# A change to a kernel

A Trainium2 kernel in raw Bass. Each change is traced through the code before it is run; then its result is given, and at the end why.

## The inputs

From the reference program:

~~~python
D_MODEL = 1024
BATCH = 1
SEQ = 256
DEPTH = 2
N_EVEN = (DEPTH + 1) // 2
N_ODD = DEPTH // 2
DN_ALPHA = (2.0 * DEPTH) ** 0.25
DN_BETA = (8.0 * DEPTH) ** -0.25
LN_EPS = 1e-5
NEG = -1e30
Q_BLOCK = 128
GM_WIDTH = D_MODEL // 2
GM_GROUPS = 4
GM_GROUP_DIM = GM_WIDTH // GM_GROUPS
GM_CHUNK = 128
MLA_HEADS = 8
MLA_NOPE = 64
MLA_ROPE = 32
MLA_V = 64
MLA_Q_RANK = D_MODEL // 4
MLA_KV_RANK = D_MODEL // 8
ROPE_BASE = 10000.0
AB_IN = 2 * GM_WIDTH + MLA_Q_RANK + MLA_KV_RANK + MLA_ROPE
AB_MIX = GM_WIDTH + MLA_HEADS * MLA_V
AB_SPLITS = (GM_WIDTH, 2 * GM_WIDTH, 2 * GM_WIDTH + MLA_Q_RANK,
             2 * GM_WIDTH + MLA_Q_RANK + MLA_KV_RANK)
NSA_HEADS = 16
NSA_GROUPS = 2
NSA_HPG = NSA_HEADS // NSA_GROUPS
NSA_DH = 64
NSA_CMP_LEN = 32
NSA_CMP_STRIDE = 16
NSA_CMP_HIDDEN = 256
NSA_SEL_LEN = 64
NSA_TOPK = 8
NSA_SEL_QBLOCK = 64
NSA_WINDOW = 512
NSA_BRANCHES = 3
NSA_KV = NSA_GROUPS * NSA_DH
C_MIX = NSA_HEADS * NSA_DH
NSA_FORCE = 1e4
MOE_GROUPS = 4
TOP_K = 2
def setup_inputs(seed=0):
    out = dict(first_inputs(seed))
    for name, value in second_inputs(seed + 1).items():
        if name != "x":
            out[name + "_2"] = value
    return out
def setup_inputs(seed=0):
    import zlib
    import numpy as np
    out = dict(_drawn_inputs(seed))
    spreads = {}
    factors = {'ab_gm_ln_b': 3.218,
     'ab_mla_q_norm': 4.335,
     'c_gate_b': 2.726,
     'mlstm_b_i_2': 45.608,
     'mlstm_norm_w_2': 3.019,
     'norm_xattn_w_2': 8.0,
     'norm_mem_w_2': 3.113,
     'norm_final_w_2': 8.411}
    for name, (base, spread) in spreads.items():
        noise = np.random.default_rng([zlib.crc32(name.encode()), seed]).standard_normal(out[name].shape)
        drawn = base * np.exp(spread * noise) if base else spread * noise
        out[name] = __import__('jax').numpy.asarray(drawn.astype(out[name].dtype))
    for name, factor in factors.items():
        out[name] = (out[name] * factor).astype(out[name].dtype)
    return out
~~~

## The kernel

This version passes the check below. Parts that the changes do not touch are left out, as marked.

~~~python
import math
from contextlib import ExitStack
import numpy as np
import concourse.bass as bass
from concourse import mybir
F32 = mybir.dt.float32
F32R = mybir.dt.float32r
I32 = mybir.dt.int32
U32 = mybir.dt.uint32
ALU = mybir.AluOpType
ACT = mybir.ActivationFunctionType
AX_X = mybir.AxisListType.X
P = 128
TOK = 256
TT = TOK // P
D = 1024
KD = D // P
SLOT = 2048
RING = 9
HIGHS = 3
# ... lines 21 to 26 left out
    def __init__(self, sem):
        self.sem, self.count, self.base = sem, 0, 0
# ... lines 29 to 37 left out
    def __init__(self, core):
        self.nc = core.nc
        self.buf, self.lows = core.sb_twice("weight_ring", [P, RING, SLOT])
        self.spare, self.highs = core.sb_twice("weights_high", [P, HIGHS, SLOT])
        self.full = [core.new_sem(f"weights_full_{i}") for i in range(RING)]
        self.used = core.new_sem("weights_used")
        self.high_ready, self.split_ready = core.new_sem("high_parts_ready"), core.new_sem("weights_split")
        self.loaded = [0] * RING
        self.tiles = 0
        self.split_tiles = []
        self.plan = []
    def view(self, n, kt, cols):
        return self.buf[:, n % RING, 0:kt * cols].rearrange("p (k n) -> p k n", k=kt)
    def low(self, n, kt, cols):
        return self.lows[:, n % RING, 0:kt * cols].rearrange("p (k n) -> p k n", k=kt)
    def high(self, s, kt, cols):
        return self.highs[:, s % HIGHS, 0:kt * cols].rearrange("p (k n) -> p k n", k=kt)
# ... lines 55 to 68 left out
    def __init__(self, ring, n, kt, cols, landed, s):
        self.ring, self.n, self.landed, self.s = ring, n, landed, s
        self.split_by = set()
        self.whole = ring.view(n, kt, cols)
        if s is not None:
            self.high, self.low = ring.high(s, kt, cols), ring.low(n, kt, cols)
# ... lines 75 to 94 left out
class Core:
    def __init__(self, nc, ctx):
        self.nc, self.ctx = nc, ctx
        self.signals = {}
        self.order = []
        self.ended = 0
        self.own_products = 0
        self.names = {}
    def sb(self, name, shape, dt=F32, ctx=None):
        times = self.names[name] = self.names.get(name, 0) + 1
        return (ctx or self.ctx).enter_context(
            self.nc.sbuf_tensor(name if times == 1 else f"{name}_{times}", shape, dt))
# ... lines 107 to 111 left out
    def new_sem(self, name):
        return self.ctx.enter_context(self.nc.semaphore(name))
    def sig(self, name):
        if name not in self.signals:
            self.signals[name] = Signal(self.new_sem(name))
        return self.signals[name]
# ... lines 118 to 152 left out
    c.ident = c.sb("ident", [P, P])
    c.tri01 = c.sb("tri01", [P, P])
    c.ones = c.sb("ones", [P, P])
    c.S, c.S_rounded = c.sb_twice("scores", [P, 2, 8, TOK])
# ... lines 157 to 167 left out
    c.xT, xl = c.sb_twice("xT", [P, KD, TOK])
    c.spare_x, c.xh = c.sb_twice("xT_high", [P, KD, TOK])
    c.xl = xl
    c.xs = (c.xh[:, :, :], xl[:, :, :])
    c.psum = c.ctx.enter_context(nc.psum_tensor("psum", [P, 8, 512], F32))
# ... lines 173 to 192 left out
    landed = c.sig(name)
# ... lines 194 to 198 left out
    landed = c.sig("params_landed")
# ... lines 200 to 208 left out
    turned, copied = c.sig("blocks_turned"), {"act": c.sig("turned_copied_act"), "dve": c.sig("turned_copied_dve"),
                                              "both": c.sig("turned_split")}
    high = c.sig("turned_high")
# ... lines 212 to 262 left out
def norm_stage(c, items, join=True, done=None):
# ... lines 264 to 353 left out
def rms_columns(c, parts, join=True):
    nc = c.nc
    turned, high, done = c.sig("rms_turned"), c.sig("rms_high"), c.sig("rms_split")
    groups = [(j, y, dst, k, t) for j, y, dst in parts for k in (0, 4) for t in range(TT)]
    bank = lambda g: 4 * groups[g][0] + g % 4
# ... lines 359 to 384 left out
    def __init__(self, xT, w, n0, width, who, take):
        self.xT, self.w, self.n0, self.width, self.who, self.take = xT, w, n0, width, who, take
        self.split = isinstance(xT, tuple)
        self.tiles = None
# ... lines 389 to 393 left out
        self.per = next(x for x in (8, 4, 2, 1) if x <= self.kt and x * self.width <= SLOT)
        self.tiles = [c.ring.next(src[:, k:k + self.per], self.split) for k in range(0, self.kt, self.per)]
# ... lines 396 to 432 left out
    def __init__(self, fill, who, take):
        self.fill, self.who, self.take, self.tiles = fill, who, take, []
# ... lines 435 to 442 left out
    def __init__(self, who, run):
        self.who, self.run = who, run
def split(eng, name, tiles):
    for tile in tiles:
        if tile.s is not None and name not in tile.split_by:
# ... lines 448 to 465 left out
    tiles = [tile for job in jobs for tile in job.tiles] + (then() if then else [])
# ... lines 467 to 495 left out
def attention(c, batches, n, dv, q, k, v, out, scale, bias, paired=True, causal=True, gated=None, join=True, ahead=()):
    nc = c.nc
    S, PT = c.S, c.PT
    scored, scaled, maxed = c.sig("scores_ready"), c.sig("scores_scaled"), c.sig("maxima_ready")
    probs, turned, copied = c.sig("probs_ready"), c.sig("probs_turned"), c.sig("turned_probs_copied")
    pv_group, written = c.sig("pv_group_done"), c.sig("outputs_written")
# ... lines 502 to 505 left out
        blocks = [(i, s) for i in range(n) for s in range(kt)]
# ... lines 507 to 617 left out
MLA_H, MLA_NOPE, MLA_ROPE, MLA_V = 8, 64, 32, 64
MLA_QK = MLA_NOPE + MLA_ROPE
MLA_QR, MLA_KVR = 256, 128
# ... lines 621 to 628 left out
        part = c.x[:, :, n0:n0 + 512]
# ... lines 630 to 633 left out
    landed = c.sig("norm_params_landed").now()
# ... lines 635 to 656 left out
    nc, arg = c.nc, c.arg
    sb = lambda name, shape, dt=F32: c.sb("ab_" + name, shape, dt, ctx)
    half = MLA_ROPE // 2
    u, v = sb("u", [P, TT, GM_W]), sb("v", [P, TT, GM_W])
    low = sb("low", [P, TT, MLA_QR + MLA_KVR + MLA_ROPE])
# ... lines 662 to 667 left out
    freq, turns = sb("freq", [P, half]), sb("turns", [P, TT, half])
# ... lines 669 to 710 left out
        for part in (c1, c2, c3):
# ... lines 712 to 789 left out
NSA_H, NSA_G, NSA_D = 16, 2, 64
NSA_HPG = NSA_H // NSA_G
CMP_LEN, CMP_STRIDE, CMP_HID = 32, 16, 256
NCMP = TOK // CMP_STRIDE - CMP_LEN // CMP_STRIDE + 1
# ... lines 794 to 797 left out
    nc, arg = c.nc, c.arg
    sb = lambda name, shape, dt=F32: c.sb("c_" + name, shape, dt, ctx)
# ... lines 800 to 802 left out
    blocks = sb("blocks", [P, 2, CMP_LEN // 2, NSA_G, NCMP])
# ... lines 804 to 831 left out
    at = lambda i: C_MIX + i * NSA_KV
# ... lines 833 to 839 left out
    parts = (c.xh[:, :, :], input_lows[:, :, :].rearrange("p t (k s) -> p (t k) s", s=TOK))
    high = c.sig("input_high")
# ... lines 842 to 856 left out
    built, hidden, squashed, compressed = c.sig("blocks_built"), c.sig("cmp_hidden"), c.sig("cmp_squashed"), c.sig("cmp_ready")
# ... lines 858 to 947 left out
    turned, copied, out_ready, taken = c.sig("cmp_turned"), c.sig("cmp_copied"), c.sig("cmp_out"), c.sig("cmp_taken")
# ... lines 949 to 998 left out
CH = 256
def claim_stream(c, n, gate, up, down):
    ring = c.ring
    p0, s0, loaded0 = ring.tiles, len(ring.split_tiles), list(ring.loaded)
# ... lines 1003 to 1009 left out
def stream_ffn(c, n, start, then, ctx):
    nc, ring = c.nc, c.ring
    y = c.x
    squashed = c.sb("ffn_squashed", [P, 2, 2 * TOK], ctx=ctx)
    hidden, hidden_low = c.sb_twice("ffn_hidden", [P, 2, 2, TOK], ctx)
    hidden_high = c.sb("ffn_hidden_high", [P, 2, 2, TOK], F32R, ctx=ctx)
    gate_squashed, hidden_ready, added = c.sig("gate_squashed"), c.sig("hidden_ready"), c.sig("chunk_added")
    p0, loaded0, s0 = start
# ... lines 1018 to 1022 left out
        first = x - (x - p0) // RING * RING
        return loaded0[x % RING] + 16 * ((x - first) // RING + 1)
    def gate_tile(j):
        return p0 if j == 0 else p0 + 2 + 3 * (j - 1)
    def up_tile(j):
        return gate_tile(j) + 1
    def down_tile(j):
        return p0 + 2 + 3 * j + (2 if j < n - 1 else 0)
# ... lines 1031 to 1033 left out
        for tile, bank in ((gate_tile(j), 0), (up_tile(j), 2)):
# ... lines 1035 to 1048 left out
        high, low = ring.high(s0 + tile - p0, 2, D), ring.low(tile, 2, D)
# ... lines 1050 to 1057 left out
    def squash(act, j, i):
        act.wait_ge(ring.used, gate_tile(j) + 1 + 3 * U * i)
        nc.scalar.activation(squashed[:, j % 2, :], c.psum[:, j % 2, :], ACT.Silu).then_inc(gate_squashed.sem, 1)
    def combine(dve, j, i):
        dve.wait_ge(ring.used, up_tile(j) + 1 + 3 * U * i)
        dve.wait_ge(gate_squashed.sem, gate_squashed.base + j + 1 + U * i)
        h, hh, hl = (x[:, j % 2].rearrange("p m t -> p (m t)") for x in (hidden, hidden_high, hidden_low))
        nc.vector.tensor_tensor(h, squashed[:, j % 2, :], c.psum[:, 2 + j % 2, :], ALU.mult)
        dve.drain()
        nc.vector.tensor_copy(hh, h)
        dve.drain()
        nc.vector.tensor_tensor(hl, h, hh.bitcast(F32), ALU.subtract).then_inc(hidden_ready.sem, 1)
# ... lines 1070 to 1103 left out
    def steps(eng, step):
        step(0, 0)
        if loops:
            with eng.Fori(0, loops) as i:
                for j in range(FIRST, FIRST + U):
                    step(j, i)
        for j in rest:
            step(j, 0)
    @c.block.scalar
    def _(act):
        def step(j, i):
            if j + 2 < n:
                round_high(act, gate_tile(j + 2), i)
            squash(act, j + 1, i)
            if j + 2 < n:
                round_high(act, up_tile(j + 2), i)
            round_high(act, down_tile(j + 1), i)
# ... lines 1121 to 1126 left out
    def _(dve):
        def step(j, i):
            if j + 2 < n:
                leave_low(dve, gate_tile(j + 2), i)
            combine(dve, j + 1, i)
            if j + 2 < n:
                leave_low(dve, up_tile(j + 2), i)
            leave_low(dve, down_tile(j + 1), i)
            add(dve, j, i)
# ... lines 1136 to 1159 left out
class SplitExpert:
    def __init__(self, c, p0, per, chunks, xg, squashed, hidden, outT, landed, used):
        self.c, self.p0, self.per, self.chunks, self.xg, self.outT = c, p0, per, chunks, xg, outT
        self.landed, self.used = landed, used
        self.s0 = len(c.ring.split_tiles)
        assert (3 * chunks) % HIGHS == 0
        self.squashed, self.hidden = squashed, hidden
        self.wide_squashed, self.wide_hidden = squashed[:, 0], hidden[:, 0]
        parts = c.S_rounded[:, 1, :, :].rearrange("p k (a s) -> p a k s", a=2)
        self.xh, self.xl = parts[:, 0], parts[:, 1]
        flat = c.xl[:, :, :].rearrange("p k t -> p (k t)")
        self.hh, self.hl = (flat[:, a:a + 512].rearrange("p (j m s) -> p j m s", j=2, m=2) for a in (0, 512))
        self.rows = c.xT[:, :, :].rearrange("p k t -> p (k t)")[:, 1024:2048]
        self.window_low, self.turned = c.sig("window_low_ready"), c.sig("hidden_turned")
        self.hidden_high, self.hidden_low = c.sig("hidden_high_ready"), c.sig("hidden_low_ready")
        self.rows_act, self.rows_dve, self.rows_turned = c.sig("rows_taken_act"), c.sig("rows_taken_dve"), c.sig("output_turned")
        self.windowed, self.half_made = c.sig("split_window_high"), c.sig("output_half_made")
        self.base = {x: x.count for x in (self.window_low, self.turned, self.hidden_high, self.hidden_low, self.windowed,
                                          self.rows_act, self.rows_dve, self.rows_turned, self.half_made)}
    def count(self, n):
        for x in self.base:
            x.count += n * (self.chunks if x in (self.turned, self.hidden_high, self.hidden_low) else 1)
        self.c.ring.split_tiles += [self.p0 + e * self.per + q for e in range(n) for q in range(3 * self.chunks)]
    def nth(self, signal, k, i, each):
        return signal.sem, each * i + (self.base[signal] + k)
# ... lines 1185 to 1190 left out
    def parts(self, q, kt, cols):
        return self.c.ring.high(self.s0 + q, kt, cols), self.c.ring.low(self.p0 + q, kt, cols)
    def wait_split(self, pe, q, i):
        pe.wait_ge(self.c.ring.split_ready, 3 * self.chunks * i + (self.s0 + q + 1))
    def tensor(self, pe, i, wait_written, spare):
        c, nc, chunks = self.c, self.c.nc, self.chunks
        psum = c.psum
        def first(q, j, bank):
            self.wait_split(pe, q, i)
            high, low = self.parts(q, KD, CH)
            for k in range(KD):
                last = three_products(nc, psum[:, bank + j % 2, 0:CH], (self.xh[:, k, :], self.xl[:, k, :]),
                                      (high[:, k, :], low[:, k, :]), k == 0, k == KD - 1)
            last.then_inc(c.ring.used, 1)
        def turn(j):
            pe.wait_ge(*self.hidden_made(j, i))
            if j == 0:
                wait_written()
            for m in range(2):
                last = nc.tensor.transpose(psum[:, 6 + j % 2, m * P:(m + 1) * P], self.hidden[:, j % 2, 0, m * P:(m + 1) * P], c.ident[:, :])
            last.then_inc(self.turned.sem, 1)
        def third(j):
            self.wait_split(pe, self.down(j), i)
            pe.wait_ge(*self.nth(self.hidden_low, j + 1, i, chunks))
            high, low = self.parts(self.down(j), 2, D)
# ... lines 1216 to 1245 left out
    def high(self, act, q, i):
        ring = self.c.ring
        self.landed(act, self.p0 + q, i)
        before = q - HIGHS if q >= HIGHS else q - HIGHS + 3 * self.chunks - self.per
        act.wait_ge(ring.used, self.per * i + (self.p0 + before + 1))
        self.c.nc.scalar.activation(ring.high(self.s0 + q, 1, SLOT), ring.view(self.p0 + q, 1, SLOT), ACT.Copy).then_inc(ring.high_ready, 1)
    def low(self, dve, q, i):
        ring = self.c.ring
        dve.wait_ge(ring.high_ready, 3 * self.chunks * i + (self.s0 + q + 1))
        self.c.nc.vector.tensor_tensor(ring.low(self.p0 + q, 1, SLOT), ring.view(self.p0 + q, 1, SLOT),
                                       ring.high(self.s0 + q, 1, SLOT).bitcast(F32), ALU.subtract).then_inc(ring.split_ready, 1)
    EARLY = 2
    def order(self, split, squash, part, next_window, next_split):
        last = self.chunks - 1
# ... lines 1260 to 1287 left out
    def scalar(self, act, i, gate_squashed, next_window):
        c, nc = self.c, self.c.nc
        def squash(j):
            self.used(act, self.p0 + self.gate(j), i)
            nc.scalar.activation(self.squashed[:, j % 2, 0, :], c.psum[:, j % 2, 0:CH], ACT.Silu).then_inc(gate_squashed.sem, 1)
        def part(j):
# ... lines 1294 to 1299 left out
    def vector(self, dve, i, o, wait_squashed, hidden_ready, written, next_window):
        c, nc = self.c, self.c.nc
        def combine(j):
            self.used(dve, self.p0 + self.up(j), i)
            wait_squashed(j)
            nc.vector.tensor_tensor(self.hidden[:, j % 2, 0, :], self.squashed[:, j % 2, 0, :], c.psum[:, 2 + j % 2, 0:CH], ALU.mult).then_inc(hidden_ready.sem, 1)
        def part(j):
# ... lines 1307 to 1315 left out
    def wide_tensor(self, pe, i, xw, hidden_ready, written, full, spare):
        c, nc, chunks = self.c, self.c.nc, self.chunks
        psum, ring = c.psum, c.ring
        body = RING // 3
        assert (chunks - 2) % body == 0
        base = chunks * i + hidden_ready.base + 1
        def two(j, turn):
            pe.wait_ge(hidden_ready.sem, body * turn + (base + j))
            for q, bank in ((self.gate(j), 0), (self.up(j), 2)):
                sem, count = full(self.p0 + self.per * i + q)
                pe.wait_ge(sem, 16 * turn + count)
                wt = ring.view(self.p0 + q, KD, CH)
# ... lines 1328 to 1332 left out
        def third(j, turn, q):
            pe.wait_ge(hidden_ready.sem, body * turn + (base + j + 1))
            if j == 0:
                pe.wait_ge(written.sem, written.base + 1 + i)
            sem, count = full(self.p0 + self.per * i + q)
            pe.wait_ge(sem, 16 * turn + count)
            wt = ring.view(self.p0 + q, 2, D)
# ... lines 1340 to 1344 left out
            last.then_inc(ring.used, 1 + (spare if j == chunks - 1 else 0))
        pe.wait_ge(*self.nth(self.hidden_high, chunks, i, chunks))
        pe.wait_ge(*self.nth(self.hidden_low, chunks, i, chunks))
        pe.drain().then_inc(self.turned.sem, chunks)
# ... lines 1349 to 1358 left out
    def wide_scalar(self, act, i, o, xw, gate_squashed, next_window):
        c, nc, chunks = self.c, self.c.nc, self.chunks
        nc.scalar.activation(xw, self.xg[:, :, bass.ds(o, TOK)], ACT.Copy).then_inc(self.hidden_high.sem, chunks)
        act.drain().then_inc(self.rows_act.sem, 1)
        act.drain().then_inc(c.ring.high_ready, 3 * chunks - self.EARLY)
        for j in range(chunks):
            self.used(act, self.p0 + self.gate(j), i)
            nc.scalar.activation(self.wide_squashed, self.halves(0), ACT.Silu).then_inc(gate_squashed.sem, 1)
# ... lines 1367 to 1370 left out
    def wide_vector(self, dve, i, o, wait_squashed, hidden_ready, written, next_window):
        c, nc, chunks = self.c, self.c.nc, self.chunks
        self.wait_split(dve, self.EARLY - 1, i)
        for q in range(self.EARLY):
            high, low = self.parts(q, 1, SLOT)
# ... lines 1376 to 1378 left out
        dve.drain().then_inc(c.ring.split_ready, 3 * chunks - self.EARLY)
        for j in range(chunks):
            self.used(dve, self.p0 + (self.up(j) if j == 0 else max(self.up(j), self.down(j - 1))), i)
            wait_squashed(j)
            nc.vector.tensor_tensor(self.wide_hidden, self.wide_squashed, self.halves(2), ALU.mult).then_inc(hidden_ready.sem, 1)
        self.used(dve, self.p0 + self.down(chunks - 1), i)
        nc.vector.tensor_copy(self.outT[:, :, bass.ds(o, TOK)],
                              c.psum[:, 4:8, :].rearrange("p b (m t) -> p (b m) t", m=2)).then_inc(written.sem, 1)
        if next_window:
            self.low(dve, 0, i + 1)
            next_window()
            self.low(dve, 1, i + 1)
# ... lines 1391 to 1403 stand in the diff
    slot = sb("slot", [P, TT, 2])
    cnt_i, off_i = sb("cnt_i", [1, n], I32), sb("off_i", [1, n], I32)
    flat = outT[:, :, :].rearrange("p k s -> p (k s)")
    G = flat[:, 2048:3072].rearrange("p (t s) -> p t s", t=TT)
    GW = flat[:, 3072:4096].rearrange("p (t s) -> p t s", t=TT)
# ... lines 1409 to 1414 stand in the diff
    gathered, padded = c.sig("rows_gathered"), c.sig("gather_copied")
    @c.block.gpsimd
    def _(pool):
        nc.gpsimd.iota(iota_i, pattern=[[1, SLOTS]], base=0, channel_multiplier=0).then_inc(*iotas.up())
        nc.gpsimd.memset(xg[:, :, SLOTS:], 0.0)
# ... lines 1420 to 1425 stand in the diff
        c.dve(nc.vector.tensor_copy(cnt[:, :], c.psum[:, 2, 0:n]))
        c.dve(nc.vector.tensor_tensor_scan(ends[:, :], c.ones[:, 0:n], cnt[:, :], 0.0, ALU.mult, ALU.add))
        c.dve(nc.vector.tensor_tensor(off[:, :], ends[:, :], cnt[:, :], ALU.subtract))
        nc.vector.tensor_copy(cnt_i[:, :], cnt[0:1, :])
        nc.vector.tensor_copy(off_i[:, :], off[0:1, :])
# ... lines 1431 to 1446 left out
    def _(pe):
        pe.wait_ge(*joined.at(1))
        nc.tensor.matmul(c.psum[:, 0, 0:n], c.tri01[:, :], member[:, 0, :], start=True, stop=True)
        nc.tensor.matmul(c.psum[:, 1, 0:n], c.ones[:, :], member[:, 0, :], start=True, stop=False)
        nc.tensor.matmul(c.psum[:, 1, 0:n], c.tri01[:, :], member[:, 1, :], start=False, stop=True)
        for t in range(TT):
            last = nc.tensor.matmul(c.psum[:, 2, 0:n], c.ones[:, :], member[:, t, :], start=(t == 0), stop=(t == TT - 1))
        last.then_inc(*ranked.up())
# ... lines 1455 to 1461 stand in the diff
        for k in range(0, KD, 2):
            dve.wait_ge(*gathered.at(k + 1))
            nc.vector.tensor_copy(xg[:, k, 0:SLOTS], c.psum[:, k, :])
    @c.block.scalar
    def _(act):
        for k in range(1, KD, 2):
            act.wait_ge(*gathered.at(k + 1))
            nc.scalar.activation(xg[:, k, 0:SLOTS], c.psum[:, k, :], ACT.Copy)
# ... lines 1470 to 1480 stand in the diff
    p0 = ring.tiles
    loaded0 = list(ring.loaded)
    turns = (n - 3) // unroll if ahead else n // unroll
    loop_end = turns * unroll
    ring.plan.append(("experts", p0, n, chunks, unroll, turns, per, gate, up, down))
    ring.tiles += n * per
    def gate_tile(x, j=0):
        if ahead:
            return p0 if x == 0 else p0 + 2 + 3 * (x - 1)
        return p0 + x * per + (0 if j == 0 else 2 + 3 * (j - 1))
    def down_tile(x, j=0):
        if ahead:
            return p0 + 2 + 3 * x + (2 if x < n - 1 else 0)
        return p0 + x * per + 2 + 3 * j + (2 if j < chunks - 1 else 0)
# ... lines 1495 to 1501 left out
    def landed(pe, tile, i):
        q = tile % RING
        sem, count = full(tile)
        pe.wait_ge(sem, turn_loads[q] * i + count)
    def used(eng, tile, i):
        eng.wait_ge(ring.used, (per * unroll) * i + (tile + 1))
    def nth(signal, k, i, step):
        return signal.sem, step * i + (signal.base + 1 + k)
    def by_width(eng, x, i, body):
        e = x + unroll * i
        count = eng.value_load(cnt_i[0:1, bass.ds(e, 1)], min_val=0, max_val=TOK)
        with eng.If(count < narrow + 1):
            body(narrow)
        with eng.Else():
# ... lines 1516 to 1619 stand in the diff
        def _(pe):
            for e in range(n):
                by_width(pe, 0, e, lambda w: way.tensor(pe, e, lambda: pe.wait_ge(*nth(written, e, 0, 0)), spare) if w == narrow
                         else way.wide_tensor(pe, e, wide_x, hidden_ready, written, full, spare))
        @c.block.scalar
# ... lines 1625 to 1635 left out
        def _(dve):
            nc.vector.memset(outT[:, 0, 0:1], 0.0).then_inc(written.sem, 1)
            nc.vector.memset(hidden[:, 0, 0, 0:1], 0.0).then_inc(hidden_ready.sem, 1)
# ... lines 1639 to 1642 left out
            way.low(dve, 1, 0)
            for e in range(n):
                here, o = o, offset(dve, 0, e + 1) if e + 1 < n else None
                following = None if o is None else (lambda: way.window_rest(dve, e + 1, o))
                squash_wait = lambda j: dve.wait_ge(*nth(gate_squashed, e * chunks + j, 0, 0))
# ... lines 1648 to 1662 stand in the diff
                         ("act", "dve")[h]) for s in range(SLOTS // P) for h in range(2)])
    mixed = c.sig("experts_mixed")
    if meanwhile is not None:
        meanwhile()
    @c.block.tensor
# ... lines 1668 to 1682 left out
def route_hier(c, layer, ctx):
    nc, arg = c.nc, c.arg
    sb = lambda name, shape, dt=F32: c.sb(f"r{layer}_" + name, shape, dt, ctx)
# ... lines 1686 to 1699 left out
    def _(pool):
        nc.gpsimd.iota(iota_i[:, :], pattern=[[1, 8]], base=0, channel_multiplier=0).then_inc(*iotas.up())
# ... lines 1702 to 1705 left out
    def _(dve):
# ... lines 1707 to 1720 left out
        nc.vector.tensor_tensor(es[:, :, :], es[:, :, :], red[:, :, :].broadcast_to([P, TT, MOE_E]), ALU.subtract).then_inc(*centred.up())
# ... lines 1722 to 1749 left out
    c.join()
    return oh, pw
def hier_moe(c, layer, meanwhile):
    nc, arg = c.nc, c.arg
    with ExitStack() as ctx:
# ... lines 1755 to 1763 stand in the diff
ML_W, CF_W, FX_W = ML_H * ML_D, D // 4, FX_H * FX_D
ML_K, CF_K = 4, 31
Z_V, Z_O, Z_IF, Z_GLU = 2 * ML_W, 3 * ML_W, 4 * ML_W, 4 * ML_W + 2 * ML_H
Z_FQ = Z_GLU + 2 * CF_W
Z_FF = Z_FQ + 3 * FX_W
# ... lines 1769 to 1780 left out
    assert [(x.n0, x.width) for x in jobs] == [(x.n0, x.width) for x in claims]
    for job, other in zip(jobs, claims):
        job.tiles, job.kt, job.per, job.ready = other.tiles, other.kt, other.per, other.ready
def hybrid_buffers(c, layer, ctx):
    arg = c.arg
    sb = lambda name, shape, dt=F32: c.sb(f"h{layer}_" + name, shape, dt, ctx)
    NT = 2 * ML_W // P
    flat, at = c.S[:, :, :, :].rearrange("p a b t -> p (a b t)"), 0
# ... lines 1789 to 1816 left out
def hybrid_mixer(c, layer, cat, buffers, claims, ahead):
# ... lines 1818 to 1830 left out
    step, convolved = c.sig("conv_step"), c.sig("convolved")
# ... lines 1832 to 1984 left out
def cross_attention(c, layer, before, after):
    nc, arg = c.nc, c.arg
    with ExitStack() as ctx:
        sb = lambda name, shape, dt=F32: c.sb(f"x{layer}_" + name, shape, dt, ctx)
        rows, mem = sb("rows", [P, TT, D]), sb("mem", [P, TT, D])
# ... lines 1990 to 2018 left out
def claim_dense_ffn(c):
    cols = lambda v: (lambda j: v.rearrange("(k p) (c f) -> c p k f", p=P, f=CH)[bass.ds(j, 1)].rearrange("a p k f -> (a p) k f"))
    rows = lambda v: (lambda j: v.rearrange("(c k p) n -> c p k n", p=P, k=2)[bass.ds(j, 1)].rearrange("a p k f -> (a p) k f"))
# ... lines 2022 to 2226 left out
~~~

## The check

Each version is built for the chip and then run in the instruction-level simulator with its race detector on. The run must end, and the outputs must be finite and agree with the reference within bounds. A version can fail by a data race, a semaphore race, a deadlock, NaN or inf, wrong values, a read of memory that it has not written, or a refusal by the build. The simulator fills memory that was never written with NaN and refuses most reads of bytes that still belong to an earlier tile.

## Change 1, to the kernel above

~~~diff
--- before.py
+++ after.py
@@ -1391,13 +1391,252 @@
     def halves(self, bank):
         return self.c.psum[:, bank, :].rearrange("p (m t) -> p m t", m=2)
 SLOTS = 2 * TOK
+class SmallExperts:
+    W = 64
+    def __init__(self, c, p0, n, unroll, xg, outT, twice, tiles, landed, used, cnt, off):
+        self.c, self.p0, self.n, self.unroll, self.xg, self.outT, self.twice = c, p0, n, unroll, xg, outT, twice
+        self.gate_tile, self.down_tile = tiles
+        self.landed, self.used, self.cnt, self.off = landed, used, cnt, off
+        self.s0 = len(c.ring.split_tiles)
+        assert 2 * unroll % HIGHS == 0 and unroll % 2 == 0
+        self.x = c.S_rounded[:, 0, :, :].rearrange("p k t -> p (k t)").rearrange("p (b k s) -> p b k s", b=2, k=KD)
+        self.wide_x = c.S[:, 1, :, :]
+        flat = c.xT[:, :, :].rearrange("p k t -> p (k t)")
+        self.rows = flat[:, 0:1024].rearrange("p (b f) -> p b f", b=2)
+        self.wide_hidden = flat[:, 1024:2048].rearrange("p (b m t) -> p b m t", b=2, m=2)
+        spare = c.spare_x[:, :, :].rearrange("p k t -> p (k t)")
+        self.hidden = spare[:, 0:512].rearrange("p (b m s) -> p b m s", b=2, m=2)
+        self.squashed = spare[:, 512:640].rearrange("p (m s) -> p m s", m=2)
+        self.wide_squashed = spare[:, 1024:1536].rearrange("p (m t) -> p m t", m=2)
+        self.windowed, self.window_low = c.sig("small_window_high"), c.sig("small_window_low")
+        self.gate_made, self.rows_taken, self.turned = c.sig("small_gate_made"), c.sig("small_rows_taken"), c.sig("small_turned")
+        self.squash_done, self.hidden_ready, self.written = c.sig("small_squashed"), c.sig("small_hidden"), c.sig("small_written")
+        self.each = {self.windowed: 1, self.window_low: 1, self.gate_made: 1, self.rows_taken: 1, self.turned: 1,
+                     self.squash_done: 2, self.hidden_ready: 2, self.written: 1}
+        self.base = {x: x.count for x in self.each}
+    def count(self):
+        for x, each in self.each.items():
+            x.count += each * self.n
+        for x in range(self.n):
+            self.c.ring.split_tiles += [self.gate_tile(x), self.gate_tile(x) + 1]
+    def of(self, signal, x, i, part=None):
+        each = self.each[signal]
+        return signal.sem, each * self.unroll * i + (self.base[signal] + each * x + (each if part is None else part))
+    def parts(self, x, a):
+        tile = self.gate_tile(x) + a
+        return self.c.ring.high(self.s0 + 2 * x + a, KD, CH), self.c.ring.low(tile, KD, CH)
+    def by_width(self, eng, x, i, small, wide):
+        count = eng.value_load(self.cnt[0:1, bass.ds(x + self.unroll * i, 1)], min_val=0, max_val=TOK)
+        with eng.If(count < self.W + 1):
+            small()
+        with eng.Else():
+            wide()
+    def offset(self, eng, x, i):
+        return eng.value_load(self.off[0:1, bass.ds(x + self.unroll * i, 1)], min_val=0, max_val=SLOTS)
+    def wait_split(self, eng, x, a, i):
+        eng.wait_ge(self.c.ring.split_ready, 2 * self.unroll * i + (self.s0 + 2 * x + a + 1))
+    def products(self, x, a):
+        psum, (high, low) = self.c.psum, self.parts(x, a)
+        for k in range(KD):
+            for w in (high, low):
+                last = self.c.nc.tensor.matmul(psum[:, x % 2, a * CH:(a + 1) * CH], self.x[:, x % 2, k, :], w[:, k, :],
+                                               start=(k == 0 and w is high), stop=(k == KD - 1 and w is low))
+        return last
+    def first(self, pe, x):
+        pe.wait_ge(*self.of(self.window_low, x, 0))
+        self.wait_split(pe, x, 0, 0)
+        if x >= 2:
+            pe.wait_ge(*self.of(self.rows_taken, x - 2, 0))
+        self.products(x, 0).then_inc(self.gate_made.sem, 1)
+    def second(self, pe, x):
+        self.wait_split(pe, x, 1, 0)
+        self.products(x, 1).then_inc(self.c.ring.used, 2)
+    def turn(self, pe, x):
+        nc, psum = self.c.nc, self.c.psum
+        pe.wait_ge(*self.of(self.rows_taken, x, 0))
+        if x >= 2:
+            pe.wait_ge(*self.of(self.hidden_ready, x - 2, 0))
+        blocks = self.rows[:, x % 2, :].rearrange("s (a f m) -> s a m f", a=2, m=2)
+        for a in range(2):
+            for m in range(2):
+                at = (2 * a + m) * self.W
+                last = nc.tensor.matmul(psum[:, 2 + x % 2, at:at + self.W], blocks[:, a, m, :], self.twice, start=True, stop=True)
+        last.then_inc(self.turned.sem, 1)
+    def third(self, pe, x):
+        nc, psum = self.c.nc, self.c.psum
+        pe.wait_ge(*self.of(self.hidden_ready, x, 0))
+        if x >= 2:
+            pe.wait_ge(*self.of(self.written, x - 2, 0))
+        self.landed(pe, self.down_tile(x), 0)
+        wt = self.c.ring.view(self.down_tile(x), 2, D)
+        for k in range(KD):
+            for m in range(2):
+                last = nc.tensor.matmul(psum[:, 4 + 2 * (x % 2) + k // 4, (k % 4) * P:(k % 4 + 1) * P], wt[:, m, k * P:(k + 1) * P],
+                                        self.hidden[:, x % 2, m, :], start=(m == 0 and k % 4 == 0), stop=(m == 1), skip_group_check=True)
+        last.then_inc(self.c.ring.used, 1)
+    def wide_first(self, pe, x):
+        nc, psum = self.c.nc, self.c.psum
+        pe.wait_ge(*self.of(self.squash_done, x, 0, 1))
+        pe.wait_ge(*self.of(self.hidden_ready, x, 0, 1))
+        for a, bank in ((0, 0), (1, 2)):
+            wt = self.c.ring.view(self.gate_tile(x) + a, KD, CH)[:, :, :].rearrange("p k (f m) -> p k m f", m=2)
+            for m in range(2):
+                for k in range(KD):
+                    last = nc.tensor.matmul(psum[:, bank + x % 2, m * TOK:(m + 1) * TOK], wt[:, k, m, :], self.wide_x[:, k, :],
+                                            start=(k == 0), stop=(k == KD - 1))
+        last.then_inc(self.c.ring.used, 2)
+        pe.wait_ge(*self.of(self.hidden_ready, x, 0))
+    def wide_third(self, pe, x):
+        nc, psum = self.c.nc, self.c.psum
+        if x >= 1:
+            pe.wait_ge(*self.of(self.written, x - 1, 0))
+        self.landed(pe, self.down_tile(x), 0)
+        wt = self.c.ring.view(self.down_tile(x), 2, D)
+        for k in range(KD):
+            for m in range(2):
+                last = nc.tensor.matmul(psum[:, 4 + k // 2, (k % 2) * TOK:(k % 2 + 1) * TOK], wt[:, m, k * P:(k + 1) * P],
+                                        self.wide_hidden[:, x % 2, m, :], start=(m == 0 and k % 2 == 0), stop=(m == 1), skip_group_check=True)
+        last.then_inc(self.c.ring.used, 1)
+        pe.wait_ge(*self.of(self.written, x, 0))
+    def tensor(self, pe):
+        for x in range(-1, self.n):
+            if x + 1 < self.n:
+                self.first(pe, x + 1)
+            if x >= 0:
+                self.turn(pe, x)
+            if x + 1 < self.n:
+                self.by_width(pe, x + 1, 0, lambda: self.second(pe, x + 1), lambda: self.wide_first(pe, x + 1))
+            if x >= 0:
+                self.by_width(pe, x, 0, lambda: self.third(pe, x), lambda: self.wide_third(pe, x))
+    def high(self, act, x, a, i):
+        ring, s = self.c.ring, self.s0 + 2 * x + a
+        self.landed(act, self.gate_tile(x) + a, i)
+        back = 2 * x + a - HIGHS
+        if back >= 0:
+            y, b = back // 2, back % 2
+            if b:
+                self.used(act, self.gate_tile(y) + 1, i)
+            else:
+                act.wait_ge(*self.of(self.gate_made, y, i))
+        elif s >= HIGHS:
+            act.wait_ge(ring.used, ring.split_tiles[s - HIGHS] + 1)
+        self.c.nc.scalar.activation(ring.high(s, 1, SLOT), ring.view(self.gate_tile(x) + a, 1, SLOT), ACT.Copy).then_inc(ring.high_ready, 1)
+    def low(self, dve, x, a, i):
+        ring, s, tile = self.c.ring, self.s0 + 2 * x + a, self.gate_tile(x) + a
+        dve.wait_ge(ring.high_ready, 2 * self.unroll * i + (s + 1))
+        self.c.nc.vector.tensor_tensor(ring.low(tile, 1, SLOT), ring.view(tile, 1, SLOT), ring.high(s, 1, SLOT).bitcast(F32),
+                                       ALU.subtract).then_inc(ring.split_ready, 1)
+    def scalar_step(self, act, x, i):
+        c, nc, n = self.c, self.c.nc, self.n
+        def squash():
+            act.wait_ge(*self.of(self.turned, x, i))
+            if x >= 1:
+                act.wait_ge(*self.of(self.hidden_ready, x - 1, i))
+            nc.scalar.activation(self.squashed, c.psum[:, 2 + x % 2, 0:2 * self.W].rearrange("p (m s) -> p m s", m=2),
+                                 ACT.Silu).then_inc(self.squash_done.sem, 2)
+        def wide_squash():
+            y = x + 1
+            o = self.offset(act, y, i)
+            if y >= 1:
+                self.used(act, self.gate_tile(y - 1) + 1, i)
+            nc.scalar.activation(self.wide_x, self.xg[:, :, bass.ds(o, TOK)], ACT.Copy).then_inc(self.squash_done.sem, 1)
+            self.used(act, self.gate_tile(y) + 1, i)
+            nc.scalar.activation(self.wide_squashed, c.psum[:, y % 2, :].rearrange("p (m t) -> p m t", m=2), ACT.Silu).then_inc(self.squash_done.sem, 1)
+        if x >= 0:
+            self.by_width(act, x, i, squash, lambda: act.drain())
+        if 0 <= x + 1 < n:
+            self.by_width(act, x + 1, i, lambda: act.drain(), wide_squash)
+        if 0 <= x + 2 < n:
+            self.high(act, x + 2, 1, i)
+        if 0 <= x + 1 < n:
+            self.used(act, self.gate_tile(x + 1) + 1, i)
+            nc.scalar.activation(self.rows[:, (x + 1) % 2, :], c.psum[:, (x + 1) % 2, :], ACT.Copy).then_inc(self.rows_taken.sem, 1)
+        if x + 3 < n:
+            self.high(act, x + 3, 0, i)
+            o = self.offset(act, x + 3, i)
+            if x + 1 >= 0:
+                self.used(act, self.gate_tile(x + 1) + 1, i)
+            nc.scalar.activation(self.x[:, (x + 3) % 2, :, 0:self.W], self.xg[:, :, bass.ds(o, self.W)],
+                                 ACT.Copy).then_inc(self.windowed.sem, 1)
+    def vector_step(self, dve, x, i):
+        c, nc, n = self.c, self.c.nc, self.n
+        def write(y):
+            o = self.offset(dve, y, i)
+            def small():
+                self.used(dve, self.down_tile(y), i)
+                made = c.psum[:, 4 + 2 * (y % 2):6 + 2 * (y % 2), :].rearrange("p b (k s) -> p (b k) s", k=4)
+                nc.vector.tensor_copy(self.outT[:, :, bass.ds(o, self.W)], made[:, :, 0:self.W]).then_inc(self.written.sem, 1)
+            def wide():
+                self.used(dve, self.down_tile(y), i)
+                nc.vector.tensor_copy(self.outT[:, :, bass.ds(o, TOK)],
+                                      c.psum[:, 4:8, :].rearrange("p b (k s) -> p (b k) s", k=2)).then_inc(self.written.sem, 1)
+            self.by_width(dve, y, i, small, wide)
+        def combine():
+            dve.wait_ge(*self.of(self.squash_done, x, i))
+            nc.vector.tensor_tensor(self.hidden[:, x % 2, :, 0:self.W], self.squashed,
+                                    c.psum[:, 2 + x % 2, 2 * self.W:4 * self.W].rearrange("p (m s) -> p m s", m=2),
+                                    ALU.mult).then_inc(self.hidden_ready.sem, 2)
+        def wide_combine():
+            y = x + 1
+            dve.wait_ge(*self.of(self.gate_made, y, i))
+            self.wait_split(dve, y, 1, i)
+            for a in range(2):
+                high, low = self.parts(y, a)
+                last = nc.vector.tensor_tensor(c.ring.view(self.gate_tile(y) + a, KD, CH), low.bitcast(F32), high.bitcast(F32), ALU.add)
+            dve.drain().then_inc(self.hidden_ready.sem, 1)
+            dve.wait_ge(*self.of(self.squash_done, y, i))
+            nc.vector.tensor_tensor(self.wide_hidden[:, y % 2], self.wide_squashed, c.psum[:, 2 + y % 2, :].rearrange("p (m t) -> p m t", m=2),
+                                    ALU.mult).then_inc(self.hidden_ready.sem, 1)
+        if x >= 1:
+            write(x - 1)
+        if x >= 0:
+            self.by_width(dve, x, i, combine, lambda: dve.drain())
+        if 0 <= x + 1 < n:
+            self.by_width(dve, x + 1, i, lambda: dve.drain(), wide_combine)
+        if 0 <= x + 2 < n:
+            self.low(dve, x + 2, 1, i)
+        if x + 3 < n:
+            self.low(dve, x + 3, 0, i)
+            o = self.offset(dve, x + 3, i)
+            dve.wait_ge(*self.of(self.windowed, x + 3, i))
+            nc.vector.tensor_tensor(self.x[:, (x + 3) % 2, :, self.W:], self.xg[:, :, bass.ds(o, self.W)],
+                                    self.x[:, (x + 3) % 2, :, 0:self.W].bitcast(F32), ALU.subtract).then_inc(self.window_low.sem, 1)
+    def steps(self, eng, step):
+        turns = (self.n - 4) // self.unroll
+        for x in range(-3, 1):
+            step(eng, x, 0)
+        with eng.Fori(0, turns) as i:
+            for x in range(1, 1 + self.unroll):
+                step(eng, x, i)
+        for x in range(1 + turns * self.unroll, self.n):
+            step(eng, x, 0)
+    def scalar(self, act):
+        self.steps(act, self.scalar_step)
+    def vector(self, dve):
+        self.c.nc.vector.memset(self.hidden, 0.0)
+        dve.drain()
+        self.steps(dve, self.vector_step)
+        self.vector_end(dve)
+    def vector_end(self, dve):
+        n, c = self.n, self.c
+        o = self.offset(dve, n - 1, 0)
+        made = c.psum[:, 4 + 2 * ((n - 1) % 2):6 + 2 * ((n - 1) % 2), :].rearrange("p b (k s) -> p (b k) s", k=4)
+        def small():
+            self.used(dve, self.down_tile(n - 1), 0)
+            c.nc.vector.tensor_copy(self.outT[:, :, bass.ds(o, self.W)], made[:, :, 0:self.W]).then_inc(self.written.sem, 1)
+        def wide():
+            self.used(dve, self.down_tile(n - 1), 0)
+            c.nc.vector.tensor_copy(self.outT[:, :, bass.ds(o, TOK)],
+                                    c.psum[:, 4:8, :].rearrange("p b (k s) -> p (b k) s", k=2)).then_inc(self.written.sem, 1)
+        self.by_width(dve, n - 1, 0, small, wide)
 def sparse_experts(c, n, chunks, unroll, narrow, rows, oh, pw, gate, up, down, outT, alpha, ctx, params=(), meanwhile=None):
     nc, ring = c.nc, c.ring
     width = SLOTS + TOK
+    ahead = chunks == 1
     sb = lambda name, shape, dt=F32: c.sb("e_" + name, shape, dt, ctx)
     if outT is None:
         outT = sb("outT", [P, KD, width])
-    xg = sb("xg", [P, KD, width]) if chunks > 1 else c.ring.spare[:, :, :].rearrange("p a b -> p (a b)")[:, 0:KD * width].rearrange("p (k s) -> p k s", k=KD)
+    xg = sb("xg", [P, KD, width])
     squashed, hidden = (c.spare_x[:, a:a + 4, :].rearrange("p (a b) t -> p a b t", a=2) for a in (0, 4))
     member, place, cnt = sb("member", [P, TT, n]), sb("place", [P, TT, n]), sb("cnt", [P, n])
     off, ends, prod = sb("off", [P, n]), sb("ends", [P, n]), sb("prod", [P, TT, 2, n])
@@ -1409,6 +1648,11 @@
     iota_i, iota = flat[:, 4096:4608].bitcast(I32), flat[:, 4608:5120]
     part = flat[:, 5120:6144].rearrange("p (t s) -> p t s", t=TT)
     spread = c.PT[:, :, :].rearrange("p a b -> p (a b)").rearrange("p (s t) -> p s t", t=TOK)
+    if ahead:
+        twice = sb("twice", [P, SmallExperts.W])
+        picked = rows[:, :, :].rearrange("p t (q k) -> p t k q", k=KD)
+    else:
+        picked = rows[:, :, :].rearrange("p t (k q) -> p t k q", k=KD)
     if params:
         load_params(c, params)
     joined, ranked, iotas, matrices = c.sig("members_ready"), c.sig("ranks_ready"), c.sig("iota_ready"), c.sig("matrices_ready")
@@ -1420,6 +1664,8 @@
     @c.block.vector
     def _(dve):
         nc.vector.tensor_tensor(member[:, :, :], oh[:, :, 0, :], oh[:, :, 1, :], ALU.add).then_inc(*joined.up())
+        if ahead:
+            nc.vector.tensor_tensor(twice[:, :], c.ident[:, 0:SmallExperts.W], c.ident[:, SmallExperts.W:], ALU.add)
         dve.wait_ge(*iotas.at(1))
         c.dve(nc.vector.tensor_copy(iota, iota_i))
         dve.wait_ge(*ranked.at(1))
@@ -1455,7 +1701,7 @@
         pe.wait_ge(*matrices.at(1))
         for k in range(KD):
             for t in range(TT):
-                last = nc.tensor.matmul(c.psum[:, k, :], rows[:, t, k * P:(k + 1) * P], G[:, t, :], start=(t == 0), stop=(t == TT - 1))
+                last = nc.tensor.matmul(c.psum[:, k, :], picked[:, t, k, :], G[:, t, :], start=(t == 0), stop=(t == TT - 1))
             last.then_inc(*gathered.up())
     @c.block.vector
     def _(dve):
@@ -1470,11 +1716,9 @@
     c.join()
     transpose_stage(c, [([GW[:, t, s * P:(s + 1) * P] for s in (2 * g, 2 * g + 1) for t in range(TT)],
                          spread[:, 2 * g:2 * g + 2, :].rearrange("p s t -> p (s t)"), ("act", "dve")[g]) for g in range(2)])
-    windowed, gate_squashed = c.sig("window_ready"), c.sig("gate_squashed")
+    gate_squashed = c.sig("gate_squashed")
     hidden_ready, written = c.sig("hidden_ready"), c.sig("expert_written")
     xw = c.S
-    ahead = chunks == 1
-    bufs = 2 if ahead else 1
     per = 3 if ahead else -(-3 * chunks // RING) * RING
     spare = per - 3 * chunks
     assert per * unroll % RING == 0
@@ -1516,104 +1760,20 @@
             body(TOK)
     def offset(eng, x, i):
         return eng.value_load(off_i[0:1, bass.ds(x + unroll * i, 1)], min_val=0, max_val=SLOTS)
-    cu = chunks * unroll
-    narrow_split = chunks > 1
-    if narrow_split:
+    if ahead:
+        small = SmallExperts(c, p0, n, unroll, xg, outT, twice[:, :], (gate_tile, down_tile), landed, used, cnt_i, off_i)
+    else:
         way = SplitExpert(c, p0, per, chunks, xg, squashed, hidden, outT, landed, used)
-    def two_products(pe, x, j, i, w):
-        q = x * chunks + j
-        if ahead or j >= 2:
-            pe.wait_ge(*nth(hidden_ready, max(0, q - 1), i, cu))
-        if j == 0:
-            pe.wait_ge(*nth(windowed, x + 1, i, unroll))
-        par = (x if ahead else j) % 2
-        for tile, bank in ((gate_tile(x, j), 0), (gate_tile(x, j) + 1, 2)):
-            landed(pe, tile, i)
-            wt = ring.view(tile, KD, CH)
-            for m in range(2):
-                for k in range(KD):
-                    last = nc.tensor.matmul(c.psum[:, bank + par, m * TOK:m * TOK + w], wt[:, k, m * P:(m + 1) * P],
-                                            xw[:, x % bufs, k, 0:w], start=(k == 0), stop=(k == KD - 1))
-            last.then_inc(ring.used, 1)
-    def third_product(pe, x, j, i, w):
-        tile = down_tile(x, j)
-        par = (x if ahead else j) % 2
-        pe.wait_ge(*nth(hidden_ready, x * chunks + j + 1, i, cu))
-        if j == 0:
-            pe.wait_ge(*nth(written, x, i, unroll))
-        landed(pe, tile, i)
-        wt = ring.view(tile, 2, D)
-        for k in range(KD):
-            for m in range(2):
-                last = nc.tensor.matmul(c.psum[:, 4 + k // 2, (k % 2) * TOK:(k % 2) * TOK + w], wt[:, m, k * P:(k + 1) * P],
-                                        hidden[:, par, m, 0:w], start=(j == 0 and m == 0 and k % 2 == 0),
-                                        stop=(j == chunks - 1 and m == 1), skip_group_check=True)
-        last.then_inc(ring.used, 1 + (spare if j == chunks - 1 else 0))
-    def halves(bank, w):
-        return c.psum[:, bank, :].rearrange("p (m t) -> p m t", m=2)[:, :, 0:w]
-    def window(act, x, i):
-        if x >= bufs:
-            used(act, gate_tile(x - bufs, chunks - 1) + 1, i)
-        elif not ahead:
-            act.wait_ge(ring.used, per * i + (p0 - per + gate_tile(0, chunks - 1) + 2 - p0))
-        o = offset(act, x, i)
-        by_width(act, x, i, lambda w: nc.scalar.activation(
-            xw[:, x % bufs, :, 0:w], xg[:, :, bass.ds(o, w)], ACT.Copy).then_inc(windowed.sem, 1))
-    def squash(act, x, j, i, w):
-        par = (x if ahead else j) % 2
-        used(act, gate_tile(x, j), i)
-        nc.scalar.activation(squashed[:, par, :, 0:w], halves(par, w), ACT.Silu).then_inc(gate_squashed.sem, 1)
-    def combine(dve, x, j, i, w):
-        par = (x if ahead else j) % 2
-        used(dve, gate_tile(x, j) + 1, i)
-        dve.wait_ge(*nth(gate_squashed, x * chunks + j, i, cu))
-        nc.vector.tensor_tensor(hidden[:, par, :, 0:w], squashed[:, par, :, 0:w], halves(2 + par, w),
-                                ALU.mult).then_inc(hidden_ready.sem, 1)
-    def write(dve, x, i, w, o):
-        used(dve, down_tile(x, chunks - 1), i)
-        dve.wait_ge(*nth(written, x, i, unroll))
-        nc.vector.tensor_copy(outT[:, :, bass.ds(o, w)],
-                              c.psum[:, 4:8, :].rearrange("p b (m t) -> p (b m) t", m=2)[:, :, 0:w]).then_inc(written.sem, 1)
-    def steps(eng, first, step):
-        first()
-        with eng.Fori(0, turns) as i:
-            for x in range(unroll):
-                step(x, i)
-        for x in range(loop_end, n):
-            step(x, 0)
-    def ahead_streams():
+    def small_streams():
         @c.block.tensor
         def _(pe):
-            by_width(pe, 0, 0, lambda w: two_products(pe, 0, 0, 0, w))
-            for x in range(n):
-                if x + 1 < n:
-                    by_width(pe, x + 1, 0, lambda w: two_products(pe, x + 1, 0, 0, w))
-                by_width(pe, x, 0, lambda w: third_product(pe, x, 0, 0, w))
+            small.tensor(pe)
         @c.block.scalar
         def _(act):
-            nc.scalar.activation(squashed[:, 0, 0, 0:1], c.ones[:, 0:1], ACT.Copy).then_inc(windowed.sem, 1)
-            def first():
-                window(act, 0, 0)
-                window(act, 1, 0)
-                by_width(act, 0, 0, lambda w: squash(act, 0, 0, 0, w))
-                window(act, 2, 0)
-            def step(x, i):
-                if x + 1 < n:
-                    by_width(act, x + 1, i, lambda w: squash(act, x + 1, 0, i, w))
-                if x + 3 < n:
-                    window(act, x + 3, i)
-            steps(act, first, step)
+            small.scalar(act)
         @c.block.vector
         def _(dve):
-            nc.vector.memset(outT[:, 0, 0:1], 0.0).then_inc(written.sem, 1)
-            nc.vector.memset(hidden[:, 0, 0, 0:1], 0.0).then_inc(hidden_ready.sem, 1)
-            dve.drain()
-            def step(x, i):
-                o = offset(dve, x, i)
-                if x + 1 < n:
-                    by_width(dve, x + 1, i, lambda w: combine(dve, x + 1, 0, i, w))
-                by_width(dve, x, i, lambda w: write(dve, x, i, w, o))
-            steps(dve, lambda: by_width(dve, 0, 0, lambda w: combine(dve, 0, 0, 0, w)), step)
+            small.vector(dve)
     def split_streams():
         wide_x = xw[:, 0, :, :]
         @c.block.tensor
@@ -1648,15 +1808,14 @@
                 by_width(dve, 0, e, lambda w: (way.vector if w == narrow else way.wide_vector)(
                     dve, e, here, squash_wait, hidden_ready, written, following))
     if ahead:
-        ahead_streams()
+        small_streams()
+        small.count()
     else:
         split_streams()
-    if narrow_split:
         way.count(n)
-    windowed.count += n + 1 if ahead else 0
-    gate_squashed.count += n * chunks
-    hidden_ready.count += n * chunks + 1
-    written.count += n + 1
+        gate_squashed.count += n * chunks * 2
+        hidden_ready.count += n * chunks * 2 + 1
+        written.count += n + 1
     c.join()
     slot_rows = c.S[:, :, :, :].rearrange("p a b t -> p (a b t)").rearrange("p (s d) -> p s d", d=D)
     transpose_stage(c, [([outT[:, 4 * h + k, s * P:(s + 1) * P] for k in range(4)], slot_rows[:, s, h * 512:(h + 1) * 512],
@@ -1755,9 +1914,9 @@
         oh, pw = route_hier(c, layer, ctx)
         one = lambda v: (lambda e, j: v[bass.ds(e, 1)].rearrange("a p k f -> (a p) k f"))
         sparse_experts(c, MOE_G * MOE_E, 1, 6, 128, c.x, oh, pw,
-                       one(arg["moe_w_gate"][layer].rearrange("e (k p) f -> e p k f", p=P)),
-                       one(arg["moe_w_up"][layer].rearrange("e (k p) f -> e p k f", p=P)),
-                       one(arg["moe_w_down"][layer].rearrange("e (k p) f -> e p k f", p=P)),
+                       one(arg["moe_w_gate"][layer].rearrange("e (p k) f -> e p k f", p=P)),
+                       one(arg["moe_w_up"][layer].rearrange("e (p k) f -> e p k f", p=P)),
+                       one(arg["moe_w_down"][layer].rearrange("e (p k) f -> e p k f", p=P)),
                        None, DN_ALPHA, ctx,
                        [(c.gain[:, :], bcast(arg["ln2_g"][layer])), (c.bias[:, :], bcast(arg["ln2_b"][layer]))], meanwhile)
 ML_H, ML_D, FX_H, FX_D = 4, 64, 8, 64
~~~

### Trace

1. Hunks in order.
 - A new class `SmallExperts` (W=64). It uses `S_rounded[:,0]`, `S[:,1]`, xT (rows, wide_hidden), spare_x (hidden, squashed), PSUM banks 0-7, the ring, the high slots and eight `small_*` signals.
 - `xg` becomes its own [P,8,768] buffer on every path.
 - `twice` and `picked` are added, and the gather uses `picked`.
 - `windowed`, `bufs` and the old streams are removed. `small_streams` is added.
 - Tail: `small.count()` on the ahead path. On the other path `gate_squashed.count += n * chunks * 2` and `hidden_ready.count += n * chunks * 2 + 1`.
 - Hier weights are viewed as `(p k)`.

2. Layout. `picked` takes feature 8q+k, and the gate weight `(p k)` takes row 8p+k, so they agree. Down uses row 2p+m. `blocks` takes columns `(f m)` at stride 2, and `wide_first` splits `(f m)` the same way. These match.

3. Narrow arithmetic. The x slot holds 64 high columns, then 64 low columns, as stationary operand. `products` gives [128,256] for each of a=0,1 in bank x%2. `turn` multiplies by `twice` = ident[:,0:64]+ident[:,64:], which adds row s to row s+64. This yields four 64-column blocks in bank 2+x%2: gate 0:128, up 128:256. `squash` and `combine` read exactly those. The a=1 `start` clears the bank's bits, but a=0 is complete by then and its data stays.

4. First trips. On ACT, x=-3 gives high(0,0) and window 0. x=-2 gives high(0,1), high(1,0) and window 1. x=-1 gives high(1,1) after gate_made(0), rows 0, then high(2,0) after `used` for expert 0. PE runs first(0), second(0), first(1), turn(0), second(1), third(0). Each PE wait refers to something issued earlier on ACT or DVE, or to a landed weight tile. `split_ready` for (0,1) needs only step -2. No cycle forms at the start.

5. Middle trip, step x. high(x+2,1) has back=2x+2, so it waits gate_made(x+1). high(x+3,0) has back=2x+3, so it waits `used` of x+1. Could high(x+2,1) overwrite high(x+1,0) while `wide_combine` still reads it? On a wide expert ACT first runs `wide_squash`, whose `used` wait needs `wide_first`, which needs hidden_ready part 1 after the DVE drain. That closes it. Slots advance 12 per turn, divisible by 3.

6. PSUM. first(x) waits rows_taken(x-2) on bank x%2. turn(x) waits hidden_ready(x-2) on bank 2+x%2. third(x) waits written(x-2) on its pair. `wide_third` waits written(x-1) beforehand and written(x) afterwards, covering banks 4-7. `wide_first` waits hidden_ready(x,1), which follows combine(x-1) on DVE. PE therefore never enters a bank with a pending reader.

7. Does `wide_third(x)` waiting for written(x) hang? write(x) opens DVE step x+1, so DVE must finish step x: wide_combine(x+1), low(x+2,1), low(x+3,0). Relative tile of gate(x+3) is 3x+8, and its slot held 3x-1, already used by wide_first(x). The windows need only `used` of x+1, issued before third(x). It proceeds.

8. SBUF reuse. hidden[x%2] is rewritten after turned(x), and PE issues third(x-2) before turn(x); matmuls complete in program order. Rows of x+1 wait for `used` after turn(x-1). `hidden` is zeroed and drained, so columns 64:128 are written before third reads them. `outT` windows overlap between experts, and the old self-wait on `written` is gone. In steps before the last, a `dve.drain()` sits between two writes on either width. At the end, write(n-1) waits for third(n-1), which follows combine(n-1), issued after write(n-2) on the strict FIFO engine. No reversed order is visible there.

9. Ends and loops. With 32 experts and unroll 6, (n-4)//6 and (n-3)//6 are both 4; MOE_G and MOE_E are not printed. The body covers 1..24, and 25..31 follow unrolled. `vector_end` writes expert 31. Small signals total 1 or 2 per expert on both widths: `squash_done` gets 2 or 1+1, `hidden_ready` 2 or 1+1. `small.count()` adds the same.

10. Space. `xg` adds 24,576 bytes to the ahead path, where it formerly lay in `ring.spare`. `outT` is also allocated there. Several allocations are left out, so the total cannot be formed.

11. The other path's tail. Who increments `gate_squashed` there? `SplitExpert.scalar` squash(j) adds 1 and `wide_scalar` adds 1, once for each j, so n*chunks in all. `hidden_ready` gets 1 from each combine plus 1 from `nc.vector.memset(hidden[:, 0, 0, 0:1], 0.0)`, so n*chunks+1. The streams are not changed, and the former bookkeeping was n*chunks and n*chunks+1. The new code records n*chunks more on each. With n=8 and chunks=5 the semaphore stands at 40 while the count says 80.

12. Who reads the count? `nth` uses `signal.base + 1 + k`, and `stream_ffn` waits `gate_squashed.base + j + 1 + U * i` and the `hidden_ready` signal of the same name. A base taken from the count would be n*chunks too high: DVE `combine` would wait for 81 where the semaphore reaches 41. ACT cannot supply the rest, since its squashes depend on PE and DVE progress. That is a permanent stall for any later dense FFN or second split expert stage. Within the split stage itself the base is taken earlier, so it still runs.

13. Is there a later user? The order of the layers and the body of `join` are left out. If the split experts are the last stage and `join` does not wait on counts, the excess is harmless.

14. Weighing. The new narrow and wide streams close on their waits; the riskiest access, `wide_combine` reading the high slot, is held by `wide_squash`'s `used` wait. The one contradiction with the increments is the doubled count. It gives a certain hang if a later stage uses those signals, which is the more likely forecast though not settled by printed lines. Space on the ahead path is a smaller risk.

Verdict before the run: it deadlocks (chance of passing: 37 in 100).

### Result

The version passed the check. It also gave the right result on a Trainium2 chip.

## Why change 1 passed

A near version failed with a data race:

~~~text
RaceCondition: Single-core race (core 0)
READ(weights_high) without proper synchronization with prior op WRITE(weights_high_rounded) which is Activation instruction #72, but this READ is only synchronized with Activation instructions through #71.
Prior Instruction I-5979 : ACT Activation wait:S[weights_used]>=13 out=[dt.float32r@weights_high_rounded_set+2048:[[6144, 128], [1, 2048]]] in=[dt.float32@weight_ring_set+12288:[[18432, 128], [1, 2048]], 0, 1, 0] func=ActivationFunctionType.Copy  update:S[high_parts_ready]++1
[cut]
~~~

From that version to this one:

~~~diff
--- before.py
+++ after.py
@@ -1537,7 +1537,8 @@
         def wide_squash():
             y = x + 1
+            o = self.offset(act, y, i)
             if y >= 1:
                 self.used(act, self.gate_tile(y - 1) + 1, i)
-            nc.scalar.activation(self.wide_x, self.xg[:, :, bass.ds(self.offset(act, y, i), TOK)], ACT.Copy).then_inc(self.squash_done.sem, 1)
+            nc.scalar.activation(self.wide_x, self.xg[:, :, bass.ds(o, TOK)], ACT.Copy).then_inc(self.squash_done.sem, 1)
             self.used(act, self.gate_tile(y) + 1, i)
             nc.scalar.activation(self.wide_squashed, c.psum[:, y % 2, :].rearrange("p (m t) -> p m t", m=2), ACT.Silu).then_inc(self.squash_done.sem, 1)
@@ -1553,7 +1554,8 @@
         if x + 3 < n:
             self.high(act, x + 3, 0, i)
+            o = self.offset(act, x + 3, i)
             if x + 1 >= 0:
                 self.used(act, self.gate_tile(x + 1) + 1, i)
-            nc.scalar.activation(self.x[:, (x + 3) % 2, :, 0:self.W], self.xg[:, :, bass.ds(self.offset(act, x + 3, i), self.W)],
+            nc.scalar.activation(self.x[:, (x + 3) % 2, :, 0:self.W], self.xg[:, :, bass.ds(o, self.W)],
                                  ACT.Copy).then_inc(self.windowed.sem, 1)
     def vector_step(self, dve, x, i):
@@ -1596,6 +1598,7 @@
         if x + 3 < n:
             self.low(dve, x + 3, 0, i)
+            o = self.offset(dve, x + 3, i)
             dve.wait_ge(*self.of(self.windowed, x + 3, i))
-            nc.vector.tensor_tensor(self.x[:, (x + 3) % 2, :, self.W:], self.xg[:, :, bass.ds(self.offset(dve, x + 3, i), self.W)],
+            nc.vector.tensor_tensor(self.x[:, (x + 3) % 2, :, self.W:], self.xg[:, :, bass.ds(o, self.W)],
                                     self.x[:, (x + 3) % 2, :, 0:self.W].bitcast(F32), ALU.subtract).then_inc(self.window_low.sem, 1)
     def steps(self, eng, step):
@@ -1634,5 +1637,5 @@
     if outT is None:
         outT = sb("outT", [P, KD, width])
-    xg = sb("xg", [P, KD, width]) if chunks > 1 else c.ring.spare[:, :, :].rearrange("p a b -> p (a b)")[:, 0:KD * width].rearrange("p (k s) -> p k s", k=KD)
+    xg = sb("xg", [P, KD, width])
     squashed, hidden = (c.spare_x[:, a:a + 4, :].rearrange("p (a b) t -> p a b t", a=2) for a in (0, 4))
     member, place, cnt = sb("member", [P, TT, n]), sb("place", [P, TT, n]), sb("cnt", [P, n])
~~~

The riskiest place is where `xg` lives. The narrow path now rounds weights through `ring.high`, whose slots are `self.highs`. `core.sb_twice` gives that buffer a second view, `self.spare`. The old ahead path put `xg` in `c.ring.spare`: KD * width = 8 * 768 = 6144 elements per partition, exactly HIGHS * SLOT = 3 * 2048. The new experts still read `xg` for their windows throughout the stage, while `high` refills those slots. The line `xg = sb("xg", [P, KD, width])` gives the windows storage of their own.

The near version's run shows what it prevents. The prior WRITE is an ACT Copy at offset 2048 of `weights_high_rounded`, which is slot 1, from ring offset 12288, which is slot 6, waiting `weights_used` >= 13. The conflicting READ is named under `weights_high`, the view that held `xg`. The message does not name the reader; it is likely ACT's own read of `self.xg` for the high window, the next Copy after this one. No wait or drain on ACT stands between the copy and that read. A wait alone would not suffice: later experts need values that the copy has overwritten. The diff also moves three `self.offset` loads into a variable `o`. That changes no semaphore wait and no address, so the move of `xg` is what removes the race.

The rule comes from the code and the message: two names over the same bytes need an order, and live data must not be overwritten. The pass on a chip was a run of this version; no chip run of the near version is shown.

The trace in hindsight. Step 10 went wrong. It noted that `xg` "formerly lay in `ring.spare`" and treated that as a matter of bytes only. It never asked why it moved, although `self.spare, self.highs = core.sb_twice("weights_high", [P, HIGHS, SLOT])` and the new `ring.high(s, 1, SLOT)` on the ahead path show the collision. Step 14 therefore named another access as the riskiest.

The forecast came from steps 11 to 14. The arithmetic of step 11 holds: the printed increments give n*chunks and n*chunks + 1, and `gate_squashed.count += n * chunks * 2` records too much. The passing version has that excess. Step 12 needs a later stage whose waits use a base taken from it; step 13 said the order was not printed, yet step 14 still rated the hang more likely. The pass shows that no wait in this run depended on it. The values n=8 and chunks=5 in step 11 are illustrative, not printed. Printed code gave a mismatch, not a waiting stage.

To carry over. When a path starts to use a buffer that has a second name, such as the high slots here, list what else that path keeps under the other name and check that it has moved. A signal count above the real increments is a hang only once a later wait that uses it is found.
